# A change to a kernel

A Trainium2 kernel in Tile for eight cores. Each change is traced through the code before it is run; then its result is given, and at the end why.

## The inputs

From the reference program:

~~~python
D_MODEL = 1024
BATCH = 1
SEQ = 512
DEPTH = 2
N_MIXERS = 2
CHUNK = 128
GMLP_WIDTH = 2 * D_MODEL
GMLP_GROUPS = 8
GMLP_GROUP_DIM = GMLP_WIDTH // GMLP_GROUPS
FOX_HEAD_DIM = 64
FOX_HEADS = D_MODEL // FOX_HEAD_DIM
FOX_WIDTH = FOX_HEADS * FOX_HEAD_DIM
Q_BLOCK = 128
D_FF = 4 * D_MODEL
N_GMLP = (DEPTH + 1) // 2
N_FOX = DEPTH // 2
RMS_EPS = 1e-6
LN_EPS = 1e-5
kernel_name = "hybrid_gmlp_fox_sqrelu_trunk"
_drawn_inputs = setup_float32
def setup_float32(seed: int = 0) -> dict:
    key = jax.random.key(0)
    ks = jax.random.split(key, 20)
    f32 = jnp.float32
    D, E, G, W, H, Dh = D_MODEL, GMLP_WIDTH, GMLP_GROUPS, FOX_WIDTH, FOX_HEADS, FOX_HEAD_DIM
    nrm = lambda k, shape, s: jax.random.normal(k, shape, f32) * s
    x = nrm(ks[0], (BATCH, SEQ, D), 1.0)
    gmlp_w_in = nrm(ks[1], (N_GMLP, D, 2 * E), D ** -0.5)
    gmlp_ln_g = 1.0 + nrm(ks[2], (N_GMLP, E), 0.02)
    gmlp_ln_b = nrm(ks[3], (N_GMLP, E), 0.02)
    gmlp_w_s = nrm(ks[4], (N_GMLP, G, CHUNK, CHUNK), CHUNK ** -0.5)
    gmlp_b_s = 1.0 + nrm(ks[5], (N_GMLP, G, CHUNK), 0.1)
    gmlp_w_out = nrm(ks[6], (N_GMLP, E, D), E ** -0.5)
    fox_w_in = nrm(ks[7], (N_FOX, D, 4 * W + H), D ** -0.5)
    fox_b_f = jnp.linspace(0.0, 4.0, H, dtype=f32)[None, :] + nrm(ks[8], (N_FOX, H), 0.1)
    fox_q_g = 1.0 + nrm(ks[9], (N_FOX, Dh), 0.02)
    fox_k_g = 1.0 + nrm(ks[10], (N_FOX, Dh), 0.02)
    fox_w_out = nrm(ks[11], (N_FOX, W, D), W ** -0.5)
    mix_norm_g = 1.0 + nrm(ks[12], (DEPTH, D), 0.02)
    mlp_norm_g = 1.0 + nrm(ks[13], (DEPTH, D), 0.02)
    mlp_w1 = nrm(ks[14], (DEPTH, D, D_FF), D ** -0.5)
    mlp_w2 = nrm(ks[15], (DEPTH, D_FF, D), D_FF ** -0.5)
    return {"x": x, "gmlp_w_in": gmlp_w_in, "gmlp_ln_g": gmlp_ln_g, "gmlp_ln_b": gmlp_ln_b,
            "gmlp_w_s": gmlp_w_s, "gmlp_b_s": gmlp_b_s, "gmlp_w_out": gmlp_w_out,
            "fox_w_in": fox_w_in, "fox_b_f": fox_b_f, "fox_q_g": fox_q_g, "fox_k_g": fox_k_g,
            "fox_w_out": fox_w_out, "mix_norm_g": mix_norm_g, "mlp_norm_g": mlp_norm_g,
            "mlp_w1": mlp_w1, "mlp_w2": mlp_w2}
def setup_float32(seed=0):
    import zlib
    import numpy as np
    out = dict(_drawn_inputs(seed))
    spreads = {}
    factors = {'gmlp_ln_g': 6.803,
     'gmlp_ln_b': 7.147,
     'fox_q_g': 8.0,
     'fox_k_g': 8.0,
     'mix_norm_g': 3.215}
    for name, (base, spread) in spreads.items():
        noise = np.random.default_rng([zlib.crc32(name.encode()), seed]).standard_normal(out[name].shape)
        drawn = base * np.exp(spread * noise) if base else spread * noise
        out[name] = __import__('jax').numpy.asarray(drawn.astype(out[name].dtype))
    for name, factor in factors.items():
        out[name] = (out[name] * factor).astype(out[name].dtype)
    return out
def setup_inputs():
    return {k: jnp.asarray(v).astype(jnp.bfloat16) for k, v in setup_float32(0).items()}
~~~

## The kernel

This version passes the check below. Lines that stand in the diff are not repeated here, as marked.

~~~python
from concourse import bass, mybir
BF = mybir.dt.bfloat16
F32 = mybir.dt.float32
ALU = mybir.AluOpType
ACTF = mybir.ActivationFunctionType
# ... lines 6 to 11 stand in the diff
        "gmlp_ln_g": (None, ALL8),
        "gmlp_ln_b": (None, ALL8),
        "gmlp_w_s": (None, ALL8, None, None),
        "gmlp_b_s": (None, ALL8, None),
        "gmlp_w_out": (None, ALL8, None),
        "fox_b_f": (None, ALL8),
        "fox_w_out": (None, ALL8, None),
# ... lines 19 to 24 stand in the diff
    out = outs[0]
    with (
        tc.sbuf_pool(name="w", bufs=1) as wp,
        tc.sbuf_pool(name="rx", bufs=1) as rp,
        tc.sbuf_pool(name="act", bufs=2) as ap_,
        tc.psum_pool(name="pa", bufs=4) as pa,
        tc.psum_pool(name="pb", bufs=4) as pb,
    ):
        uid = [0]
        def one(shape, dt, name):
            return wp.tile(shape, dt, name=name)
        def psa(shape, dt=F32):
            uid[0] += 1
            return pa.tile(shape, dt, name=f"pa{uid[0]}", tag="a")
        def psb(shape, dt=F32):
            uid[0] += 1
            return pb.tile(shape, dt, name=f"pb{uid[0]}", tag="b")
        def tmp(shape, dt, tag, bufs=2):
            uid[0] += 1
            return ap_.tile(shape, dt, name=f"{tag}{uid[0]}", tag=tag, bufs=bufs)
# ... lines 45 to 122 stand in the diff
        V.tensor_copy(cols[:, 0:16], ct[:])
        gmix0 = cols[:, 0:8]
        gmix1 = cols[:, 8:16]
        gmlp0 = cols[:, 16:24]
        gmlp1 = cols[:, 24:32]
        qg, kg, bs = cols[:, 32:33], cols[:, 33:34], cols[:, 34:35]
        def bc(ap2, shape):
# ... lines 130 to 352 stand in the diff
                    mm(sc[:, n - 128 : n], ident[:], cmask[:], start=False, stop=True)
# ... lines 354 to 416 stand in the diff
~~~

## The check

Each version is built for the chip and then run in the instruction-level simulator with its race detector on. The run must end, and the outputs must be finite and agree with the reference within bounds. A version can fail by a data race, a semaphore race, a deadlock, NaN or inf, wrong values, a read of memory that it has not written, or a refusal by the build. The simulator fills memory that was never written with NaN and refuses most reads of bytes that still belong to an earlier tile. Tile gives a tile its slot at its first write; tiles of one tag take their slots in the order in which the code first writes them, while other ready work may be reordered; a deadlock over slots is found when the kernel is built.

## Change 1, to the kernel above

~~~diff
--- before.py
+++ after.py
@@ -6,6 +6,7 @@
 AX = mybir.AxisListType
 GROUPS = [list(range(8))]
 NCH = 4
+I32 = mybir.dt.int32
 ALL8 = ("core_a", "core_b", "hbm")
 def input_shard_spec():
     return {
@@ -19,6 +20,15 @@
         "mlp_w1": (None, None, ALL8),
         "mlp_w2": (None, ALL8, None),
     }
+ORDER = (
+    "G1a.0 G1a.1 G1b.0 G1b.1 G1a.2 G1a.3 G1b.2 G2a.0 G1b.3 G2b.0 G2a.1 G2c.0 G2b.1 G2c.1 G2a.2 G2b.2 R0.0 "
+    "G2c.2 R0.1 G2a.3 S0.0 G2b.3 S0.1 M1.0 G2c.3 R0.2 M1.1 M2.0 R0.3 M1.2 M2.1 R1.0 S0.2 M1.3 S1.0 M2.2 "
+    "R1.1 S0.3 S1.1 M2.3 F1.0 R1.2 F1.1 S1.2 R1.3 F2.0 S1.3 F3.0 F2.1 F1.2 F4.0 F1.3 F3.1 F5.0 F2.2 F6.0 "
+    "F7.0 F4.1 F3.2 F2.3 F5.1 F6.1 R2.0 F7.1 F4.2 F3.3 S2.0 F5.2 F6.2 F7.2 R2.1 F4.3 S2.1 F5.3 N1.0 F6.3 "
+    "R2.2 F7.3 N1.1 S2.2 N2.0 R2.3 N2.1 S2.3 N1.2 R3.0 R3.1 N1.3 N2.2 N2.3 OUT.0 OUT.1 R3.2 R3.3 OUT.2 "
+    "OUT.3 "
+)
+PACE = {"G1b": 2, "G2c": 3, "M1": 4, "M2": 3, "F1": 3, "F7": 3}
 def kernel(tc, ins, outs):
     nc = tc.nc
     V, S, G, PE, SY = nc.vector, nc.scalar, nc.gpsimd, nc.tensor, nc.sync
@@ -45,78 +55,88 @@
         mm = PE.matmul
         sp_pid = SY.partition_id()
         dv_pid = V.partition_id()
+        SYNC = mybir.DependencyInfo(mybir.DependencyClass.Sync, mybir.DependencyReason.DATA)
         xt = [one([128, 1024], BF, f"xt{c}") for c in range(NCH)]
         rows = one([128, 128], BF, "rows")
-        SY.dma_start(out=xt[0][:], in_=ins["x"][0, 0:128, :])
         gin = one([128, 8, 512], BF, "gin")
         gin_src = ins["gmlp_w_in"][0].rearrange("(k p) f -> p k f", p=128)
+        SY.dma_start(out=xt[0][:], in_=ins["x"][0, 0:128, :])
         SY.dma_start(out=rows[0:16, :], in_=ins["mix_norm_g"].rearrange("i (k p) -> (i k) p", p=128))
-        SY.dma_start(out=gin[:, :, 256:512], in_=gin_src[:, :, bass.ds(sp_pid * 256 + 2048, 256)])
-        SY.dma_start(out=gin[:, :, 0:256], in_=gin_src[:, :, bass.ds(sp_pid * 256, 256)])
-        for c in range(1, NCH):
-            SY.dma_start(out=xt[c][:], in_=ins["x"][0, 128 * c : 128 * c + 128, :])
-        SY.dma_start(out=rows[16:32, :], in_=ins["mlp_norm_g"].rearrange("i (k p) -> (i k) p", p=128))
-        for h in range(2):
-            SY.dma_start(out=rows[32:33, 64 * h : 64 * h + 64], in_=ins["fox_q_g"][0:1, :])
-            SY.dma_start(out=rows[33:34, 64 * h : 64 * h + 64], in_=ins["fox_k_g"][0:1, :])
-        SY.dma_start(out=rows[34:35, :], in_=ins["gmlp_b_s"][0])
+        for q in range(2):
+            ks = slice(4 * q, 4 * q + 4)
+            for j in (1, 0):
+                SY.dma_start(out=gin[:, ks, 256 * j : 256 * j + 256], in_=gin_src[:, ks, bass.ds(sp_pid * 256 + 2048 * j, 256)])
+            SY.dma_start(out=xt[1 + q][:], in_=ins["x"][0, 128 * q + 128 : 128 * q + 256, :])
+        SY.dma_start(out=xt[3][:], in_=ins["x"][0, 384:512, :])
         ws_raw = one([128, 128], BF, "ws_raw")
         SY.dma_start(out=ws_raw[:], in_=ins["gmlp_w_s"][0, 0])
         lng = one([128, 256], BF, "lng")
         lnb = one([128, 256], BF, "lnb")
         SY.dma_start(out=lng[:], in_=ins["gmlp_ln_g"][0].partition_broadcast(128))
         SY.dma_start(out=lnb[:], in_=ins["gmlp_ln_b"][0].partition_broadcast(128))
+        SY.dma_start(out=rows[34:35, :], in_=ins["gmlp_b_s"][0])
+        SY.dma_start(out=rows[16:32, :], in_=ins["mlp_norm_g"].rearrange("i (k p) -> (i k) p", p=128))
+        gout = one([128, 2, 1024], BF, "gout")
+        gout_src = ins["gmlp_w_out"][0].rearrange("(k p) f -> p k f", p=128)
+        w1 = [one([128, 8, 512], BF, f"w1_{i}") for i in range(2)]
+        w2 = [one([128, 4, 1024], BF, f"w2_{i}") for i in range(2)]
+        fw = one([128, 8, 512], BF, "fw")
+        ff = one([128, 8, 2], BF, "ff")
+        fout = one([128, 1024], BF, "fout")
         bf_bc = one([128, 2], BF, "bf_bc")
-        SY.dma_start(out=bf_bc[:], in_=ins["fox_b_f"][0].partition_broadcast(128))
-        gout = one([128, 2, 1024], BF, "gout")
-        SY.dma_start(out=gout[:], in_=ins["gmlp_w_out"][0].rearrange("(k p) f -> p k f", p=128))
-        w1, w2 = [], []
+        fsrc = ins["fox_w_in"][0].rearrange("(k p) f -> p k f", p=128)
+        late = []
+        def later(o, i):
+            late.append((o, i))
+        for q in range(2):
+            later(gout[:, q], gout_src[:, q])
         def load_mlp(i):
-            a = one([128, 8, 512], BF, f"w1_{i}")
-            b = one([128, 4, 1024], BF, f"w2_{i}")
             sa = ins["mlp_w1"][i].rearrange("(k p) f -> p k f", p=128)
             sb = ins["mlp_w2"][i].rearrange("(k p) f -> p k f", p=128)
-            for q in range(2):
-                SY.dma_start(out=a[:, 4 * q : 4 * q + 4, :], in_=sa[:, 4 * q : 4 * q + 4, :])
-            for q in range(2):
-                SY.dma_start(out=b[:, 2 * q : 2 * q + 2, :], in_=sb[:, 2 * q : 2 * q + 2, :])
-            w1.append(a)
-            w2.append(b)
+            for q in range(4):
+                later(w1[i][:, 2 * q : 2 * q + 2, :], sa[:, 2 * q : 2 * q + 2, :])
+            for q in range(4):
+                later(w2[i][:, q], sb[:, q])
         load_mlp(0)
-        fw = one([128, 8, 4, 128], BF, "fw")
-        ff = one([128, 8, 2], BF, "ff")
-        fsrc = ins["fox_w_in"][0].rearrange("(k p) f -> p k f", p=128)
+        for h in range(2):
+            later(rows[32:33, 64 * h : 64 * h + 64], ins["fox_q_g"][0:1, :])
+            later(rows[33:34, 64 * h : 64 * h + 64], ins["fox_k_g"][0:1, :])
+        later(bf_bc[:], ins["fox_b_f"][0].partition_broadcast(128))
         for j in range(4):
-            SY.dma_start(out=fw[:, :, j, :], in_=fsrc[:, :, bass.ds(sp_pid * 128 + 1024 * j, 128)])
-        SY.dma_start(out=ff[:], in_=fsrc[:, :, bass.ds(sp_pid * 2 + 4096, 2)])
-        fout = one([128, 1024], BF, "fout")
-        SY.dma_start(out=fout[:], in_=ins["fox_w_out"][0])
+            later(fw[:, :, 128 * j : 128 * j + 128], fsrc[:, :, bass.ds(sp_pid * 128 + 1024 * j, 128)])
+        later(ff[:], fsrc[:, :, bass.ds(sp_pid * 2 + 4096, 2)])
+        later(fout[:], ins["fox_w_out"][0])
         load_mlp(1)
+        def load(n, gate):
+            for _ in range(n):
+                if late:
+                    o, i = late.pop(0)
+                    d = SY.dma_start(out=o, in_=i)
+                    if gate is not None:
+                        tc.add_manual_dep(d.ins, gate.ins.name, SYNC, reason="pace the weight loads")
+        warm = one([128, 2], F32, "warm")
+        V.memset(warm[:], 0.0)
+        S.activation(warm[:, 1:2], warm[:, 0:1], ACTF.Gelu_apprx_tanh)
         ident = one([128, 128], BF, "ident")
+        identf = one([128, 128], F32, "identf")
         ones = one([128, 128], BF, "ones")
-        bones = one([128, 128], BF, "bones")
-        tri = one([128, 128], BF, "tri")
+        trif = one([128, 128], F32, "trif")
         cmask = one([128, 128], BF, "cmask")
-        mhalf = one([128, 1], F32, "mhalf")
-        eps6 = one([128, 1], F32, "eps6")
         G.memset(ident[:], 0.0)
         G.affine_select(out=ident[:], in_=ident[:], pattern=[[-1, 128]], compare_op=ALU.not_equal, fill=1.0, base=0, channel_multiplier=1)
-        G.memset(mhalf[:], -0.5)
-        V.memset(eps6[:], 1e-6)
         V.memset(ones[:], 1.0)
-        V.memset(bones[:], 0.0)
-        V.memset(bones[0:64, 0:64], 1.0)
-        V.memset(bones[64:128, 64:128], 1.0)
-        G.affine_select(out=tri[:], in_=ones[:], pattern=[[1, 128]], compare_op=ALU.is_ge, fill=0.0, base=0, channel_multiplier=-1)
         V.memset(cmask[:], 0.0)
-        G.affine_select(out=cmask[:], in_=cmask[:], pattern=[[-1, 128]], compare_op=ALU.is_ge, fill=-1e30, base=0, channel_multiplier=1)
+        V.memset(trif[:], 1.0)
+        V.tensor_copy(identf[:], ident[:])
         wsm = one([128, 128], BF, "wsm")
         G.affine_select(out=wsm[:], in_=ws_raw[:], pattern=[[-1, 128]], compare_op=ALU.is_ge, fill=0.0, base=0, channel_multiplier=1)
+        G.affine_select(out=trif[:], in_=trif[:], pattern=[[1, 128]], compare_op=ALU.is_ge, fill=0.0, base=0, channel_multiplier=-1)
+        G.affine_select(out=cmask[:], in_=cmask[:], pattern=[[-1, 128]], compare_op=ALU.is_ge, fill=-1e30, base=0, channel_multiplier=1)
         qp = [one([128, 2, 128], BF, f"qp{c}") for c in range(NCH)]
-        vp = [one([128, 2, 128], BF, f"vp{c}") for c in range(NCH)]
+        xpad = [one([128, 8, 128], BF, f"xpad{c}") for c in range(NCH)]
         for c in range(NCH):
-            V.memset(qp[c][:], 0.0)
-            V.memset(vp[c][:], 0.0)
+            G.memset(qp[c][:], 0.0)
+            G.memset(xpad[c][:], 0.0)
         cols = one([128, 40], F32, "cols")
         ct = psa([128, 16], BF)
         PE.transpose(ct[:], rows[0:16, :], ident[0:16, 0:16])
@@ -130,223 +150,255 @@
             return ap2.unsqueeze(2).to_broadcast(shape)
         def bcm(ap2, shape):
             return ap2.unsqueeze(1).to_broadcast(shape)
+        def rsqrt1(x256, tag):
+            y = tmp([128, 1], F32, tag + "y", 4)
+            t = tmp([128, 1], F32, tag + "t", 4)
+            V.tensor_scalar(y[:].bitcast(I32), x256.bitcast(I32), -0.5, 1597463007.0, ALU.mult, ALU.add)
+            for k in (-3.0, -12.0):
+                V.tensor_scalar(t[:], y[:], y[:], x256, ALU.mult, ALU.mult)
+                V.scalar_tensor_tensor(y[:], t[:], k, y[:], ALU.add, ALU.mult)
+            return y
+        def rsqrtn(x256, n, tag):
+            y = tmp([128, n], F32, tag + "y", 4)
+            t = tmp([128, n], F32, tag + "t", 4)
+            V.tensor_scalar(y[:].bitcast(I32), x256.bitcast(I32), -0.5, 1597463007.0, ALU.mult, ALU.add)
+            for k in (-3.0, -12.0):
+                V.tensor_tensor(t[:], y[:], y[:], ALU.mult)
+                V.tensor_tensor(t[:], t[:], x256, ALU.mult)
+                V.scalar_tensor_tensor(y[:], t[:], k, y[:], ALU.add, ALU.mult)
+            return y
         rs = {}
         ag = {}
         for s in range(4):
             for c in range(NCH):
                 rs[s, c] = rp.tile([128, 8, 128], BF, name=f"rs{s}_{c}")
-                ag[s, c] = rp.tile([128, 8, 128], BF, name=f"ag{s}_{c}")
+                ag[s, c] = rp.tile([128, 1024], BF, name=f"ag{s}_{c}")
         st = [rp.tile([128, 8, 6], F32, name=f"st{c}") for c in range(NCH)]
         souts = [t[:] for t in (*rs.values(), *ag.values(), *st)]
         nsem = 32 + NCH
         xo = [one([128, 8, 16], F32, f"xo{c}") for c in range(NCH)]
+        z = [one([128, 512], BF, f"z{c}") for c in range(NCH)]
+        vt = [one([128, 128], BF, f"vt{c}") for c in range(NCH)]
+        kT = one([128, 512], BF, "kT")
+        cbn = one([128, 2, 512], F32, "cbn")
+        wsT = one([128, 128], BF, "wsT")
         with tc.collective(replica_groups=GROUPS, shared_outs=souts, sems=nsem) as cc:
             sems = iter(cc.sems)
             def bcast(dst, src, pat, kind):
                 sem = next(sems)
                 inc = cc.remote_dma_broadcast_einops(dst, src, remote_sem=sem, **{kind: pat})
                 cc.wait_inc(sem, inc, acquire=[dst])
-            z = [one([128, 512], BF, f"z{c}") for c in range(NCH)]
-            for c in range(NCH):
+            live = {}
+            def G1a(c):
                 sq = tmp([128, 1024], BF, "sqx", 1)
                 ssx = tmp([128, 1], F32, "ssx", 4)
-                S.activation(sq[:], xt[c][:], ACTF.Square, accum_out=ssx[:])
-                ms = tmp([128, 1], F32, "msx", 4)
-                V.tensor_scalar(ms[:], ssx[:], 1.0 / 1024, 1e-6, ALU.mult, ALU.add)
-                rstd = tmp([128, 1], F32, "rstdx", 4)
-                G.tensor_tensor(rstd[:], ms[:], mhalf[:], ALU.pow)
                 xps = psa([128, 8, 128], BF)
                 for k in range(8):
                     PE.transpose(xps[:, k, :], xt[c][:, 128 * k : 128 * k + 128], ident[:])
                 hT = tmp([128, 8, 128], BF, "hT", 2)
-                V.tensor_tensor(hT[:], xps[:], bc(gmix0, [128, 8, 128]), ALU.mult)
+                V.tensor_tensor(hT[:, 0:4], xps[:, 0:4], bc(gmix0[:, 0:4], [128, 4, 128]), ALU.mult)
+                for k in range(4, 8):
+                    S.activation(hT[:, k], xps[:, k], ACTF.Copy, scale=gmix0[:, k : k + 1])
+                S.activation(sq[:], xt[c][:], ACTF.Square, accum_out=ssx[:])
+                ms = tmp([128, 1], F32, "msx", 4)
+                V.tensor_scalar(ms[:], ssx[:], 0.25, 2.56e-4, ALU.mult, ALU.add)
+                rstd = rsqrt1(ms[:], "rx")
                 V.tensor_copy(xo[c][:], xps[:, :, bass.ds(dv_pid * 16, 16)])
+                live["g1", c] = hT, rstd
+            def G1b(c):
+                hT, rstd = live["g1", c]
                 uv = psa([128, 512])
                 for k in range(8):
                     mm(uv[:], hT[:, k, :], gin[:, k, :], start=(k == 0), stop=(k == 7))
                 S.activation(z[c][:], uv[:], ACTF.Gelu_apprx_tanh, scale=rstd[:])
                 bst = tmp([128, 6], F32, "bst", 4)
-                V.bn_stats(bst[:], z[c][:, 256:512])
+                gate = V.bn_stats(bst[:], z[c][:, 256:512])
                 bcast(st[c][:], bst[:], "R p f -> S p R f", "repeat")
-            ct3 = psa([128, 36], BF)
-            PE.transpose(ct3[:, 0:35], rows[0:35, :], ident[0:35, 0:35])
-            V.tensor_copy(cols[:, 16:35], ct3[:, 16:35])
-            V.tensor_scalar(qg, qg, 0.125, None, ALU.mult)
-            wsT = one([128, 128], BF, "wsT")
-            wps = psa([128, 128], BF)
-            PE.transpose(wps[:], wsm[:], ident[:])
-            V.tensor_copy(wsT[:], wps[:])
+                return gate
+            def CONST():
+                ct3 = psa([128, 36], BF)
+                PE.transpose(ct3[:, 0:35], rows[0:35, :], ident[0:35, 0:35])
+                V.tensor_copy(cols[:, 16:35], ct3[:, 16:35])
+                wps = psa([128, 128], BF)
+                PE.transpose(wps[:], wsm[:], ident[:])
+                V.tensor_copy(wsT[:], wps[:])
             def evac_a2a(s, c, pA, pB):
                 snd = tmp([128, 8, 8, 16], BF, "snd", 3)
                 sv = snd[:].rearrange("p s d t -> p d s t")
-                S.activation(sv[:, 0:4], pA[:].rearrange("p d (s t) -> p d s t", s=8), ACTF.Copy)
+                gate = S.activation(sv[:, 0:4], pA[:].rearrange("p d (s t) -> p d s t", s=8), ACTF.Copy)
                 V.tensor_copy(sv[:, 4:8], pB[:].rearrange("p d (s t) -> p d s t", s=8))
                 bcast(rs[s, c][:], snd[:].rearrange("p s d t -> p s (d t)"), "R p S f -> S p R f", "rearrange")
+                return gate
             def reduce_rs(s, c):
-                y = tmp([128, 8, 16], F32, "y", 3)
-                V.tensor_reduce(
-                    y[:].rearrange("p d t -> p (d t)"), rs[s, c][:].rearrange("p r f -> p f r"), AX.X, ALU.add
-                )
-                return y
+                yp = psa([128, 128])
+                for r in range(8):
+                    mm(yp[:], ident[:], rs[s, c][:, r, :], start=(r == 0), stop=(r == 7))
+                return yp[:].rearrange("p (d t) -> p d t", d=8)
             def sumsq(c):
                 sq = tmp([128, 8, 16], BF, "sqo", 3)
-                V.tensor_tensor(sq[:], xo[c][:], xo[c][:], ALU.mult)
+                S.activation(sq[:], xo[c][:], ACTF.Square)
+                return sq
+            def ssum(sq):
                 ss = psa([128, 16])
                 for k in range(8):
                     mm(ss[:], ones[:], sq[:, k, :], start=(k == 0), stop=(k == 7))
                 return ss
             def send_h(s, c, h):
-                bcast(ag[s, c][:], h[:].rearrange("p d t -> p (d t)"), "R p f -> S p R f", "repeat")
-            def norm_deferred(s, c, g):
-                h = tmp([128, 8, 16], BF, "h", 4)
-                V.tensor_tensor(h[:], xo[c][:], bc(g, [128, 8, 16]), ALU.mult)
+                bcast(ag[s, c][:].rearrange("p (r f) -> p r f", r=8), h[:].rearrange("p t d -> p (t d)"), "R p f -> S p R f", "repeat")
+            def hview(h):
+                return h[:].rearrange("p t d -> p d t")
+            def rhs(s, c, k):
+                return ag[s, c][:].rearrange("p (n d) -> p d n", d=8)[:, k]
+            def norm_full(s, c, g, sq):
+                ss = ssum(sq)
+                ms = tmp([128, 16], F32, "msn", 3)
+                V.tensor_scalar(ms[:], ss[:], 0.25, 2.56e-4, ALU.mult, ALU.add)
+                r = rsqrtn(ms[:], 16, "rn")
+                h = tmp([128, 16, 8], BF, "h", 4)
+                V.tensor_tensor(hview(h), live["xg", c][:], bcm(r[:], [128, 8, 16]), ALU.mult)
                 send_h(s, c, h)
-                ss = sumsq(c)
-                r2 = one([128, 16], F32, f"r2_{s}_{c}")
-                V.tensor_scalar(r2[:], ss[:], 1.0 / 1024, 1e-6, ALU.mult, ALU.add)
-                V.reciprocal(r2[:], r2[:])
-                return r2
-            def norm_full(s, c, g):
-                ss = sumsq(c)
-                lt = tmp([128, 16], F32, "lt", 3)
-                S.activation(lt[:], ss[:], ACTF.Ln, scale=1.0 / 1024, bias=eps6[:])
-                r = tmp([128, 16], F32, "r", 3)
-                S.activation(r[:], lt[:], ACTF.Exp, scale=-0.5)
-                xg = tmp([128, 8, 16], F32, "xg", 3)
-                V.tensor_tensor(xg[:], xo[c][:], bc(g, [128, 8, 16]), ALU.mult)
-                h = tmp([128, 8, 16], BF, "h", 4)
-                V.tensor_tensor(h[:], xg[:], bcm(r[:], [128, 8, 16]), ALU.mult)
-                send_h(s, c, h)
-            def rhs(s, c, k):
-                return ag[s, c][:].rearrange("p r (d t) -> p d r t", d=8)[:, k]
-            r2s = {}
-            for c in range(NCH):
+            def G2a(c):
                 mv = tmp([128, 2], F32, "mv", 3)
                 V.bn_aggr(mv[:], st[c][:].rearrange("p r f -> p (r f)"))
-                ve = tmp([128, 1], F32, "ve", 3)
-                V.tensor_scalar(ve[:], mv[:, 1:2], 1e-5, None, ALU.add)
-                rv = tmp([128, 1], F32, "rv", 3)
-                G.tensor_tensor(rv[:], ve[:], mhalf[:], ALU.pow)
                 v1 = tmp([128, 256], F32, "v1")
                 V.scalar_tensor_tensor(v1[:], z[c][:, 256:512], mv[:, 0:1], lng[:], ALU.subtract, ALU.mult)
+                ve = tmp([128, 1], F32, "ve", 3)
+                V.tensor_scalar(ve[:], mv[:, 1:2], 256.0, 2.56e-3, ALU.mult, ALU.add)
+                rv = rsqrt1(ve[:], "rv")
                 vn = tmp([128, 256], BF, "vn")
                 V.scalar_tensor_tensor(vn[:], v1[:], rv[:], lnb[:], ALU.mult, ALU.add)
                 sp = psa([128, 256])
                 mm(sp[:], wsT[:], vn[:], start=True, stop=True)
                 o = tmp([128, 256], BF, "o")
                 V.scalar_tensor_tensor(o[:], sp[:], bs, z[c][:, 0:256], ALU.add, ALU.mult)
+                live["o", c] = o
+            def G2b(c):
                 ops = psa([128, 2, 128], BF)
                 for j in range(2):
-                    PE.transpose(ops[:, j, :], o[:, 128 * j : 128 * j + 128], ident[:])
+                    PE.transpose(ops[:, j, :], live["o", c][:, 128 * j : 128 * j + 128], ident[:])
                 oT = tmp([128, 2, 128], BF, "oT")
                 S.activation(oT[:], ops[:], ACTF.Copy)
+                live["oT", c] = oT
+            def G2c(c):
+                oT = live["oT", c]
                 pp = [psb([128, 4, 128]) for _ in range(2)]
                 for d in range(8):
                     for k in range(2):
                         mm(pp[d // 4][:, d % 4, :], gout[:, k, 128 * d : 128 * d + 128], oT[:, k, :], start=(k == 0), stop=(k == 1))
-                evac_a2a(0, c, *pp)
-            def gmlp_tail(c):
+                return evac_a2a(0, c, *pp)
+            def R0(c):
                 y = reduce_rs(0, c)
-                V.tensor_tensor(xo[c][:], xo[c][:], y[:], ALU.add)
-                r2s[c] = norm_deferred(0, c, gmlp0)
+                V.tensor_tensor(xo[c][:], xo[c][:], y, ALU.add)
+                h = tmp([128, 16, 8], BF, "h", 4)
+                V.tensor_tensor(hview(h), xo[c][:], bc(gmlp0, [128, 8, 16]), ALU.mult)
+                send_h(0, c, h)
+                live["sq", c] = sumsq(c)
+            def S0(c):
+                ss = ssum(live["sq", c])
+                r2 = tmp([128, 16], F32, "r2", 4)
+                V.tensor_scalar(r2[:], ss[:], 1.0 / 1024, 1e-6, ALU.mult, ALU.add)
+                V.reciprocal(r2[:], r2[:])
+                live["r2", c] = r2
             def m1(s, i, c):
                 hp = psa([128, 4, 128])
                 for f in range(4):
                     for k in range(8):
                         mm(hp[:, f, :], w1[i][:, k, 128 * f : 128 * f + 128], rhs(s, c, k), start=(k == 0), stop=(k == 7))
                 r = tmp([128, 4, 128], BF, "relu")
-                S.activation(r[:], hp[:], ACTF.Relu)
-                a = tmp([128, 4, 128], BF, "sqr", 3)
+                gate = S.activation(r[:], hp[:], ACTF.Relu)
+                a = tmp([128, 4, 128], BF, "sqr", 4)
                 V.tensor_tensor(a[:], r[:], r[:], ALU.mult)
-                return a
-            def m2(s, i, c, a):
+                live["a", c] = a
+                return gate
+            def M1(c):
+                return m1(0, 0, c)
+            def N1(c):
+                return m1(2, 1, c)
+            def M2(c):
+                a = live["a", c]
                 pp = [psb([128, 4, 128]) for _ in range(2)]
                 for d in range(8):
                     for k in range(4):
-                        mm(pp[d // 4][:, d % 4, :], w2[i][:, k, 128 * d : 128 * d + 128], a[:, k, :], start=(k == 0), stop=(k == 3))
-                evac_a2a(s, c, *pp)
-            def mlp_res(s, c):
-                y = reduce_rs(s, c)
+                        mm(pp[d // 4][:, d % 4, :], w2[0][:, k, 128 * d : 128 * d + 128], a[:, k, :], start=(k == 0), stop=(k == 3))
+                return evac_a2a(1, c, *pp)
+            def R1(c):
+                y = reduce_rs(1, c)
                 y2 = tmp([128, 8, 16], F32, "y2", 3)
-                V.tensor_tensor(y2[:], y[:], bcm(r2s[c][:], [128, 8, 16]), ALU.mult)
+                V.tensor_tensor(y2[:], y, bcm(live["r2", c][:], [128, 8, 16]), ALU.mult)
                 V.tensor_tensor(xo[c][:], xo[c][:], y2[:], ALU.add)
-            acts = {}
-            for c in range(NCH):
-                gmlp_tail(c)
-                acts[c] = m1(0, 0, c)
-                if c:
-                    m2(1, 0, c - 1, acts[c - 1])
-            m2(1, 0, 3, acts[3])
-            kT = one([128, 512], BF, "kT")
-            cbn = one([128, 2, 512], F32, "cbn")
-            gps, ogs = {}, {}
-            def f1(c):
-                mlp_res(1, c)
-                norm_full(1, c, gmix1)
-                hc = tmp([128, 8, 128], BF, "hc")
-                V.tensor_copy(
-                    hc[:].rearrange("p d (r t) -> p r d t", r=8), ag[1, c][:].rearrange("p r (d t) -> p r d t", d=8)
-                )
-                qk = psa([128, 3, 128])
-                for j, jj in enumerate((0, 1, 3)):
-                    for k in range(8):
-                        mm(qk[:, j, :], fw[:, k, jj, :], hc[:, k, :], start=(k == 0), stop=(k == 7))
-                vf = psa([128, 130])
+                live["sq", c] = sumsq(c)
+                xg = tmp([128, 8, 16], F32, "xg", 3)
+                V.tensor_tensor(xg[:], xo[c][:], bc(gmix1, [128, 8, 16]), ALU.mult)
+                live["xg", c] = xg
+            def S1(c):
+                norm_full(1, c, gmix1, live["sq", c])
+            def F1(c):
+                pj = psa([128, 512])
                 for k in range(8):
-                    mm(vf[:, 0:128], hc[:, k, :], fw[:, k, 2, :], start=(k == 0), stop=(k == 7))
+                    mm(pj[:], rhs(1, c, k), fw[:, k, :], start=(k == 0), stop=(k == 7))
+                fl = psa([128, 2])
                 for k in range(8):
-                    mm(vf[:, 128:130], hc[:, k, :], ff[:, k, :], start=(k == 0), stop=(k == 7))
+                    mm(fl[:], rhs(1, c, k), ff[:, k, :], start=(k == 0), stop=(k == 7))
+                ss = tmp([128, 4], F32, "ssq", 3)
+                for j in range(4):
+                    sq = tmp([128, 64], F32, "sqq", 2)
+                    S.activation(sq[:], pj[:, 64 * j : 64 * j + 64], ACTF.Square, accum_out=ss[:, j : j + 1])
+                ms = tmp([128, 4], F32, "msq", 3)
+                V.tensor_scalar(ms[:], ss[:], 4.0, 2.56e-4, ALU.mult, ALU.add)
+                rq = rsqrtn(ms[:], 4, "rq")
+                qn = tmp([128, 4, 64], F32, "qn")
+                V.tensor_tensor(qn[:], pj[:, 0:256].rearrange("p (j f) -> p j f", j=4), bc(rq[:], [128, 4, 64]), ALU.mult)
+                u = tmp([128, 2], F32, "u")
+                V.tensor_tensor(u[:], fl[:], bf_bc[:], ALU.add)
+                e = tmp([128, 2], F32, "e")
+                V.scalar_tensor_tensor(e[:], u[:], -1.0, u[:], ALU.mult, ALU.min)
+                S.activation(e[:], e[:], ACTF.Exp)
+                gate = S.activation(vt[c][:], pj[:, 256:384], ACTF.Copy)
+                sg = tmp([128, 128], F32, "sg", 3)
+                S.activation(sg[:], pj[:, 384:512], ACTF.Tanh, scale=0.5)
+                V.tensor_scalar(sg[:], sg[:], 0.5, 0.5, ALU.mult, ALU.add)
+                live["sg", c] = sg
+                nu = tmp([128, 2], F32, "nu")
+                V.scalar_tensor_tensor(nu[:], e[:], 6.0, e[:], ALU.add, ALU.mult)
+                de = tmp([128, 2], F32, "de")
+                V.tensor_scalar(de[:], e[:], 4.0, 6.0, ALU.mult, ALU.add)
+                V.reciprocal(de[:], de[:])
+                y0 = tmp([128, 2], F32, "y0")
+                V.tensor_tensor(y0[:], nu[:], de[:], ALU.mult)
+                E = tmp([128, 2], F32, "E")
+                S.activation(E[:], y0[:], ACTF.Exp)
+                num = tmp([128, 2], F32, "num")
+                V.scalar_tensor_tensor(num[:], e[:], 1.0, E[:], ALU.add, ALU.subtract)
+                den = tmp([128, 2], F32, "den")
+                V.scalar_tensor_tensor(den[:], e[:], 1.0, E[:], ALU.add, ALU.add)
+                V.reciprocal(den[:], den[:])
+                V.tensor_tensor(num[:], num[:], den[:], ALU.mult)
+                V.scalar_tensor_tensor(y0[:], num[:], 2.0, y0[:], ALU.mult, ALU.add)
+                nl = tmp([128, 2], F32, "nl")
+                V.tensor_scalar(u[:], u[:], 0.0, None, ALU.min)
+                V.tensor_tensor(nl[:], y0[:], u[:], ALU.subtract)
+                live["qn", c] = qn, nl
+                return gate
+            def F2(c):
+                qn, nl = live["qn", c]
+                qkT = psa([128, 2, 128])
+                for j in range(2):
+                    PE.transpose(qkT[:, j, :], qn[:, 2 * j : 2 * j + 2, :].rearrange("p a b -> p (a b)"), identf[:])
                 for h in range(2):
-                    S.activation(vp[c][:, h, 64 * h : 64 * h + 64], vf[:, 64 * h : 64 * h + 64], ACTF.Copy)
-                u = tmp([128, 2], F32, "u")
-                V.tensor_tensor(u[:], vf[:, 128:130], bf_bc[:], ALU.add)
-                na = tmp([128, 2], F32, "na")
-                V.scalar_tensor_tensor(na[:], u[:], -1.0, u[:], ALU.mult, ALU.min)
-                S.activation(na[:], na[:], ACTF.Exp)
-                S.activation(na[:], na[:], ACTF.Ln, bias=1.0)
-                nl = tmp([128, 2], F32, "nl")
-                mu = tmp([128, 2], F32, "mu")
-                V.tensor_scalar(mu[:], u[:], 0.0, None, ALU.min)
-                V.tensor_tensor(nl[:], na[:], mu[:], ALU.subtract)
-                hi = tmp([128, 2], BF, "hi")
-                V.tensor_copy(hi[:], nl[:])
-                lo = tmp([128, 2], F32, "lo")
-                V.tensor_tensor(lo[:], nl[:], hi[:], ALU.subtract)
-                hib = tmp([128, 2, 128], BF, "hib")
-                lob = tmp([128, 2, 128], BF, "lob")
-                V.tensor_copy(hib[:], bc(hi[:], [128, 2, 128]))
-                V.tensor_copy(lob[:], bc(lo[:], [128, 2, 128]))
+                    hs = slice(64 * h, 64 * h + 64)
+                    V.tensor_scalar(qp[c][hs, h, :], qkT[hs, 0, :], qg[hs], 0.125, ALU.mult, ALU.mult)
+                S.activation(kT[:, 128 * c : 128 * c + 128], qkT[:, 1, :], ACTF.Copy, scale=kg)
                 cb = psa([128, 2, 128])
                 for h in range(2):
-                    mm(cb[:, h, :], hib[:, h, :], tri[:], start=True, stop=False)
-                    mm(cb[:, h, :], lob[:, h, :], tri[:], start=False, stop=True)
+                    mm(cb[:, h, :], nl[:, h : h + 1].to_broadcast([128, 128]), trif[:], start=True, stop=True)
                 dst = cbn[:, :, 128 * c : 128 * c + 128]
                 if c == 0:
                     V.tensor_copy(dst, cb[:])
                 else:
                     V.tensor_tensor(dst, cb[:], cbn[:, :, 128 * c - 1 : 128 * c].to_broadcast([128, 2, 128]), ALU.add)
-                sq = tmp([128, 2, 128], BF, "sqqk")
-                S.activation(sq[:], qk[:, 0:2, :], ACTF.Square)
-                ss = psa([128, 2, 128])
-                mm(ss[:], bones[:], sq[:], start=True, stop=True)
-                lt = tmp([128, 2, 128], F32, "ltqk")
-                S.activation(lt[:], ss[:], ACTF.Ln, scale=1.0 / 64, bias=eps6[:])
-                rq = tmp([128, 2, 128], F32, "rqk")
-                S.activation(rq[:], lt[:], ACTF.Exp, scale=-0.5)
-                for h in range(2):
-                    hs = slice(64 * h, 64 * h + 64)
-                    V.scalar_tensor_tensor(qp[c][hs, h, :], qk[hs, 0, :], qg[hs], rq[hs, 0, :], ALU.mult, ALU.mult)
-                V.scalar_tensor_tensor(kT[:, 128 * c : 128 * c + 128], qk[:, 1, :], kg, rq[:, 1, :], ALU.mult, ALU.mult)
-                e = tmp([128, 128], F32, "eg", 3)
-                S.activation(e[:], qk[:, 2, :], ACTF.Exp, scale=-1.0)
-                V.tensor_scalar(e[:], e[:], 1.0, None, ALU.add)
-                sg = tmp([128, 128], F32, "sg", 4)
-                V.reciprocal(sg[:], e[:])
-                gps[c] = sg
-            def attn(c):
+            def F3(c):
                 n = 128 * (c + 1)
-                oT = psb([128, 128])
-                pts = []
+                res = []
                 for h in range(2):
                     sc = psa([128, 512])
                     mm(sc[:, 0:n], qp[c][:, h, :], kT[:, 0:n], start=True, stop=False)
@@ -354,63 +406,88 @@
                     L = tmp([128, 512], F32, "L", 2)
                     nm = tmp([128, 1], F32, "nm", 4)
                     V.tensor_tensor_reduce(L[:, 0:n], sc[:, 0:n], cbn[:, h, 0:n], -1.0, 3e38, ALU.add, ALU.min, nm[:])
-                    P = tmp([128, 512], BF, "P", 2)
-                    rsum = tmp([128, 1], F32, "rsum", 4)
+                    P = tmp([128, 512], BF, "P", 4)
+                    rsum = tmp([128, 1], F32, "rsum", 6)
                     S.activation(P[:, 0:n], L[:, 0:n], ACTF.Exp, scale=-1.0, bias=nm[:], accum_out=rsum[:])
-                    ri = tmp([128, 1], F32, "ri", 4)
-                    V.reciprocal(ri[:], rsum[:])
-                    dg = tmp([128, 128], BF, "dg", 3)
-                    V.tensor_scalar(dg[:], ident[:], ri[:], None, ALU.mult)
-                    pt = psa([128, 4, 128])
+                    V.reciprocal(rsum[:], rsum[:])
+                    res.append((P, rsum))
+                live["P", c] = res
+            def F4(c):
+                pts = []
+                pt = psa([128, 8, 128], BF)
+                for h in range(2):
+                    P, _ = live["P", c][h]
                     for j in range(c + 1):
-                        mm(pt[:, j, :], P[:, 128 * j : 128 * j + 128], dg[:], start=True, stop=True)
-                    PT = tmp([128, 4, 128], BF, "PT", 3)
+                        PE.transpose(pt[:, 4 * h + j, :], P[:, 128 * j : 128 * j + 128], ident[:])
+                    PT = tmp([128, 4, 128], BF, "PT", 4)
                     if h == 0:
                         S.activation(PT[:, 0 : c + 1, :], pt[:, 0 : c + 1, :], ACTF.Copy)
                     else:
-                        V.tensor_copy(PT[:, 0 : c + 1, :], pt[:, 0 : c + 1, :])
+                        V.tensor_copy(PT[:, 0 : c + 1, :], pt[:, 4 : 5 + c, :])
                     pts.append(PT)
+                live["PT", c] = pts
+            def F5(c):
+                ot = psa([128, 128])
+                og = tmp([128, 128], BF, "og")
                 for h in range(2):
+                    hs = slice(64 * h, 64 * h + 64)
                     for j in range(c + 1):
-                        mm(oT[:], vp[j][:, h, :], pts[h][:, j, :], start=(h == 0 and j == 0), stop=(h == 1 and j == c))
-                og = tmp([128, 128], BF, "og")
-                V.tensor_tensor(og[:], oT[:], gps[c][:], ALU.mult)
+                        mm(ot[:, hs], live["PT", c][h][:, j, :], vt[j][:, hs], start=(j == 0), stop=(j == c))
+                    V.scalar_tensor_tensor(og[:, hs], ot[:, hs], live["P", c][h][1][:], live["sg", c][:, hs], ALU.mult, ALU.mult)
+                live["og", c] = og
+            def F6(c):
+                ogp = psa([128, 128], BF)
+                PE.transpose(ogp[:], live["og", c][:], ident[:])
+                ogT = tmp([128, 128], BF, "ogT")
+                S.activation(ogT[:], ogp[:], ACTF.Copy)
+                live["ogT", c] = ogT
+            def F7(c):
                 pp = [psb([128, 4, 128]) for _ in range(2)]
                 for d in range(8):
-                    mm(pp[d // 4][:, d % 4, :], fout[:, 128 * d : 128 * d + 128], og[:], start=True, stop=True)
-                evac_a2a(2, c, *pp)
-            for c in range(NCH):
-                f1(c)
-                if c:
-                    attn(c - 1)
-            attn(3)
-            def fox_tail(c):
+                    mm(pp[d // 4][:, d % 4, :], fout[:, 128 * d : 128 * d + 128], live["ogT", c][:], start=True, stop=True)
+                return evac_a2a(2, c, *pp)
+            def R2(c):
                 y = reduce_rs(2, c)
-                V.tensor_tensor(xo[c][:], xo[c][:], y[:], ALU.add)
-                r2s[c] = norm_deferred(2, c, gmlp1)
-            def fin(c):
-                mlp_res(3, c)
-                h = tmp([128, 8, 16], BF, "h", 4)
-                V.tensor_copy(h[:], xo[c][:])
-                send_h(3, c, h)
-                hc = tmp([128, 8, 128], BF, "hc")
-                V.tensor_copy(
-                    hc[:].rearrange("p d (r t) -> p r d t", r=8), ag[3, c][:].rearrange("p r (d t) -> p r d t", d=8)
-                )
-                tps = psb([128, 8, 128], BF)
-                for d in range(8):
-                    PE.transpose(tps[:, d, :], hc[:, d, :], ident[:])
-                ot = tmp([128, 8, 128], BF, "ot")
-                S.activation(ot[:, 0:4], tps[:, 0:4], ACTF.Copy)
-                V.tensor_copy(ot[:, 4:8], tps[:, 4:8])
-                SY.dma_start(out=out[0, 128 * c : 128 * c + 128, :], in_=ot[:].rearrange("p d f -> p (d f)"))
-            for c in range(NCH):
-                fox_tail(c)
-                acts[c] = m1(2, 1, c)
-                if c:
-                    m2(3, 1, c - 1, acts[c - 1])
-                if c > 1:
-                    fin(c - 2)
-            m2(3, 1, 3, acts[3])
-            fin(2)
-            fin(3)
+                V.tensor_tensor(xo[c][:], xo[c][:], y, ALU.add)
+                live["sq", c] = sumsq(c)
+                xg = tmp([128, 8, 16], F32, "xg", 3)
+                V.tensor_tensor(xg[:], xo[c][:], bc(gmlp1, [128, 8, 16]), ALU.mult)
+                live["xg", c] = xg
+            def S2(c):
+                norm_full(2, c, gmlp1, live["sq", c])
+                V.tensor_copy(xpad[c][:, :, bass.ds(dv_pid * 16, 16)], xo[c][:])
+            def N2(c):
+                a = live["a", c]
+                snd = tmp([128, 8, 128], BF, "snd2", 2)
+                for q in range(2):
+                    pp = psb([128, 4, 128])
+                    for k in range(4):
+                        mm(pp[:], a[:, k, :], w2[1][:, k, 512 * q : 512 * q + 512], start=(k == 0), stop=False)
+                    for d in range(4):
+                        mm(pp[:, d, :], xpad[c][:, 4 * q + d, :], ident[:], start=False, stop=(d == 3))
+                    if q == 0:
+                        S.activation(snd[:, 0:4], pp[:], ACTF.Copy)
+                    else:
+                        V.tensor_copy(snd[:, 4:8], pp[:])
+                bcast(rs[3, c][:], snd[:], "R p S f -> S p R f", "rearrange")
+            def R3(c):
+                yp = psa([128, 128])
+                for r in range(8):
+                    mm(yp[:], ident[:], rs[3, c][:, r, :], start=(r == 0), stop=(r == 7))
+                h = tmp([128, 128], BF, "hlast", 2)
+                V.tensor_copy(h[:], yp[:])
+                bcast(ag[3, c][:].rearrange("p (r f) -> p r f", r=8), h[:], "R p f -> S p R f", "repeat")
+            def OUT(c):
+                SY.dma_start(out=out[0, 128 * c : 128 * c + 128, :], in_=ag[3, c][:])
+            stages = dict(G1a=G1a, G1b=G1b, G2a=G2a, G2b=G2b, G2c=G2c, R0=R0, S0=S0, M1=M1, M2=M2, R1=R1, S1=S1)
+            stages.update(F1=F1, F2=F2, F3=F3, F4=F4, F5=F5, F6=F6, F7=F7, R2=R2, S2=S2, N1=N1, N2=N2, R3=R3, OUT=OUT)
+            done = set()
+            for item in ORDER.split():
+                name, c = item.split(".")
+                gate = stages[name](int(c))
+                done.add(item)
+                if item == "G1b.3":
+                    CONST()
+                    S.activation(warm[:, 1:2], z[3][:, 0:1], ACTF.Exp)
+                if name in PACE:
+                    load(PACE[name], gate)
~~~

### Trace

**Step 1. The hunks in order.**
- Constants: `I32`, the `ORDER` string and the `PACE` counts are added.
- Loads: `gin` loads in k-halves. Weights, `rows[32:34]`, `bf_bc`, `fw`, `ff` and `fout` go into a list `late`, which `load(n, gate)` pops.
- Constant tiles: `warm`, `identf`, `trif` and `xpad` are new; `bones`, `tri`, `mhalf`, `eps6` and `vp` go.
- Arithmetic: `rsqrt1` and `rsqrtn` replace `pow` and Ln/Exp.
- Layout: `ag` becomes `[128, 1024]`, with `h` as `[128, 16, 8]`.
- Stages: the loops become functions keyed by chunk. The preparation of `wsT` and `cols[:, 16:35]` becomes `CONST()`.
- Reductions move to PE with `ident`. Attention is token-major. The last MLP adds x through `xpad`.
- Driver: runs `ORDER`, calls `CONST()` at `G1b.3`, then `load`.

**Step 2. Is the bit-trick square root right?**
For `rsqrt1`, X = 0.25·ssx + 2.56e-4, which is 256·(ssx/1024 + 1e-6). The seed is 1597463007 − 0.5·bits, computed in fp32. The VectorE page says integers are exact only below 2^24, so the seed loses some low bits, which only perturbs a guess.
First trip: `(t - 3) * y` is −2 times the Newton value y'. Second trip: t = 4·X·y'², and (t − 12)·(−2y') = 16·y''. Since 16·rsqrt(X) = rsqrt(X/256), the scale closes. The factors 256/2.56e-3 (LN) and 4/2.56e-4 (64-wide heads) fit the same form.

**Step 3. Does the new gather layout keep token order?**
`h` is flattened as `"p t d -> p (t d)"`, so source r lands at r·128 + t·8 + d. `rhs` views `"p (n d) -> p d n"` with d=8, giving n = 16r + t. Token 17 is r=1, t=1, which is n=17. The order holds.

**Step 4. Does the last MLP sum correctly?**
In `N2` the four matmuls fill `pp` as [tokens, 512] with `start` only at k=0, then four `xpad` matmuls use `start=False`. Every column has its written bit set by then, so they add. Each core's `xpad` is zero outside its 16 tokens, so the sum over cores adds x once. `R3` receives [tokens, R, 128 features] and sums over R. This closes on the PSUM accumulation rule.

**Step 5. Slots held across stages.**
`sqo` has 3 buffers. The first writes run R0.0, R0.1, R0.2, R0.3, and the fourth needs S0.0, which stands before it in `ORDER`. For R1.2, S0.0 to S0.3 all stand earlier too.
`qn` has 2: F1.2 needs F2.0 and F1.3 needs F2.1, both earlier.
`sg` has 3: the F1.3 Tanh takes the slot that F5.0 reads, and `ORDER` has `F1.3 F3.1 F5.0`. Is this a cycle? F5.0 needs F4.0 and F3.0 results, none of which depends on F1.3. F3.1 needs F2.1, also earlier. `pj` of F1.3 holds one of four "a" banks while the others turn over. No printed line closes a cycle, provided other ready work may move ahead, so this remains a weaker concern.

**Step 6. Who writes `wsT` and `bs` before the first read?**
The removed block wrote them between the first chunk loop and the second:
`V.tensor_copy(cols[:, 16:35], ct3[:, 16:35])` and `V.tensor_copy(wsT[:], wps[:])`.
Both now live only in `CONST()`, which runs at:
`if item == "G1b.3": CONST()`.
By hand, `ORDER` begins: G1a.0, G1a.1, G1b.0, G1b.1, G1a.2, G1a.3, G1b.2, **G2a.0**, G1b.3. So `G2a(0)` is emitted one item before `CONST()`.
`G2a` contains `mm(sp[:], wsT[:], vn[:], start=True, stop=True)` and `V.scalar_tensor_tensor(o[:], sp[:], bs, ...)`.
Is there any earlier writer? `wsT = one([128, 128], BF, "wsT")` only declares it. `wsm` is a different tile. `cols` has earlier writes to columns 0:16 only, by `V.tensor_copy(cols[:, 0:16], ct[:])`; `bs` is column 34. Nothing writes either one.
Could the tracker order the read after the later write? Dependencies follow the emitted sequence, so the later copy can only be a write after the read, never its producer. The read of `wsT` has no writer at all on any schedule, and by the slot rule the tile has no bytes of its own yet.

**Step 7. Does `CONST()` itself read complete data?**
`PE.transpose(ct3[:, 0:35], rows[0:35, :], ident[0:35, 0:35])` reads rows 0 to 34. Rows 16:32 and 34 are loaded up front. Rows 32 and 33 are in `late`.
The list order is 2 `gout`, 4 `w1_0`, 4 `w2_0`, then the four q/k gain pieces at entries 11 to 14.
Pops: G1b.0 makes 2, G1b.1 makes 4, G1b.2 makes 6; G2a is not in `PACE`. At G1b.3 `CONST()` runs before `load(PACE[name], gate)`. Six entries have gone, so rows 32 and 33 are unwritten. Entry 11 is issued at G2c.0, entries 12 to 14 at G2c.1.
This is a second read of never-written bytes. `qg` and `kg` would never hold the gains, since `cols` is not refreshed. The tensor engine page describes a transpose as a matmul with identity, so the NaN fill of those rows might spread to other columns too.

**Step 8. Other late loads.**
`gout` entries 1 and 2 are issued at G1b.0, before G2c.0. `w1_0` is complete at G1b.2, before M1.0. `w2_0` is complete by G2c.0 (11 popped), before M2.0. G2c totals 12 and M1 16, so all 29 entries run out soon after: 8 + 12 = 20 after G2c.3, with M1.0 lifting it to 21 or more, and `fw` entries 16 to 19 well before F1.0. These close.

**Step 9. Weighing.**
The arithmetic, layouts and most slot counts stand. Two reads precede their only writers on every schedule: chunk 0's `wsT` and `bs` in `G2a.0`, and rows 32 and 33 in `CONST()`. The first is met first. It is a read of memory never written; NaN in the outputs would be the consequence if the read were let through, and a slot complaint at build is a smaller possibility. The forecast is a failure by a read of unwritten memory.

Verdict before the run: it reads memory that it has not written, or goes out of bounds (chance of passing: 4 in 100).

### Result

The version read memory that it had not written, or went out of bounds.

~~~text
concourse.bass_interp.WorkerFailure: Worker process crashed during simulation: 1 (exit code 1), 2 (exit code 1), 3 (exit code 1), 4 (exit code 1), 5 (exit code 1), 6 (exit code 1), 7 (exit code 1), 8 (exit code 1)
Worker 1 raised RuntimeError: Attempt to read data for sbuf tensor wsT_237 (id: 90) accessed memory that's uninitialized
(The other workers' errors are in this exception's `raised`, and on stderr.)
~~~

## Trying a fix

Step 6 found the fault: the message's `wsT_237` is the `wsT` that `G2a.0` reads before `CONST()`. The repair runs `CONST()` at `G1b.2`, keeping the `z[3]` warm-up at `G1b.3`, and loads rows 32 and 33 up front, which mends step 7's read.

~~~diff
--- before.py
+++ after.py
@@ -100,6 +100,6 @@
         load_mlp(0)
         for h in range(2):
-            later(rows[32:33, 64 * h : 64 * h + 64], ins["fox_q_g"][0:1, :])
-            later(rows[33:34, 64 * h : 64 * h + 64], ins["fox_k_g"][0:1, :])
+            SY.dma_start(out=rows[32:33, 64 * h : 64 * h + 64], in_=ins["fox_q_g"][0:1, :])
+            SY.dma_start(out=rows[33:34, 64 * h : 64 * h + 64], in_=ins["fox_k_g"][0:1, :])
         later(bf_bc[:], ins["fox_b_f"][0].partition_broadcast(128))
         for j in range(4):
@@ -487,6 +487,7 @@
                 gate = stages[name](int(c))
                 done.add(item)
+                if item == "G1b.2":
+                    CONST()
                 if item == "G1b.3":
-                    CONST()
                     S.activation(warm[:, 1:2], z[3][:, 0:1], ACTF.Exp)
                 if name in PACE:
~~~

`CONST()` now stands before `G2a.0`, and all 35 rows have writers before its transpose. The paced list falls from 29 to 25 entries, so every weight arrives no later in the list than before. No tile is added, and the two PSUM tiles of `CONST()` are read at once. What remains is a fault that the early stop hid, such as in the square roots, the attention or the last sum; step 2 to step 4 make that less likely. Chance of passing: 85 in 100.

The patched version passed the check.

The pass confirms that `CONST()` at `G1b.2` gives `wsT` and `bs` their writers before `G2a.0`, and that rows 32 and 33 are filled for its transpose; the patched version was not run on a chip. The patch cures the fault. It gives up the pacing of the four gain pieces and the place of `CONST()` after `G1b.3`. Neither hunk was run alone, so the run does not prove the row loads necessary.

## Why change 1 failed

The rule comes from the code and the check: a tile that a matmul multiplies by or a VectorE instruction reads, as `wsT` and `bs` are here, may be read only after an instruction emitted earlier has written it. Dependencies follow emission, so a later copy can never supply an earlier read. Before the change the same writes stood after the first chunk loop and ahead of the loop that holds the matmul.

On a device the values would be wrong too (inferred from the code, not run): chunk 0 would multiply by whatever bytes lie in `wsT` and add whatever lies in column 34 of `cols`, and no line of the kernel prevents it.

The trace in hindsight. Step 6 decided it. Step 8 is false in "8 + 12 = 20 after G2c.3, with M1.0 lifting it to 21 or more": `M1.0` precedes `G2c.3`, so the count is 17 after `G2c.2`, 21 after `M1.0` and 24 after `G2c.3`; the 29th entry goes at `M2.0`. Its conclusion survives.

Step 7's second fault is real in the code but not in the printed message; the patched version does not have it. Step 5 left the `sg` slot order as a weaker concern that rests on the check's statement that other ready work may be reordered; the patched version keeps those lines, so that schedule builds and runs. The build complaint that step 9 mentioned did not occur.

To carry over. When straight-line setup becomes a function called from an ordered stage list, walk the list for the first stage that reads each of its outputs, and check that every input it reads has already been issued at the call.
